# A change to a kernel

A Trainium2 kernel in Tile. Each change is traced through the code before it is run; then its result is given, and at the end why.

## The inputs

From the reference program:

~~~python
D_MODEL = 1024
BATCH = 1
SEQ = 256
DEPTH = 1
EPS = 1e-6
HG_HEADS = 8
HG_KDIM = 128
HG_VDIM = 128
HG_CHUNK = 64
HG_WIDTH_K = HG_HEADS * HG_KDIM
HG_WIDTH_V = HG_HEADS * HG_VDIM
MLA_HEADS = 8
MLA_Q_RANK = 384
MLA_KV_RANK = 256
MLA_NOPE = 128
MLA_ROPE = 64
MLA_VDIM = 128
MLA_QK_DIM = MLA_NOPE + MLA_ROPE
ROPE_THETA = 10000.0
Q_BLOCK = 128
N_BRANCH = 2
IN_SPLITS = (HG_WIDTH_K, HG_WIDTH_K, HG_WIDTH_V, HG_WIDTH_V, MLA_Q_RANK, MLA_KV_RANK, MLA_ROPE, D_MODEL, D_MODEL)
IN_COLS = sum(IN_SPLITS)
N_GROUPS = 8
EXPERTS_PER_GROUP = 8
N_EXPERTS = N_GROUPS * EXPERTS_PER_GROUP
TOP_K_IN_GROUP = 2
EXPERT_FF = 512
MOE_BLOCK = 128
HEAD_DIM = 64
MOBA_HEADS = 8
MOBA_BLOCK = 256
MOBA_TOPK = 3
MOBA_Q_CHUNK = 8
DSA_HEADS = 8
DSA_TOPK = 256
DSA_Q_CHUNK = 16
IDX_HEADS = 8
IDX_DIM = 64
MEM_LEN = 256
X_HEADS = 4
X_HEAD_DIM = 128
RMS_EPS = 1e-6
N_BRANCH_2 = 3
MOBA_W = MOBA_HEADS * HEAD_DIM
DSA_W = DSA_HEADS * HEAD_DIM
X_W = X_HEADS * X_HEAD_DIM
NEG_INF = -jnp.inf
def setup_inputs(seed=0):
    out = dict(first_inputs(seed))
    for name, value in second_inputs(seed + 1).items():
        if name != "x":
            out[name + "_2"] = value
    return out
def setup_inputs(seed=0):
    import zlib
    import numpy as np
    out = dict(_drawn_inputs(seed))
    spreads = {}
    factors = {'hg_out_norm_w': 3.606,
     'mla_q_norm_w': 8.0,
     'mla_kv_norm_w': 6.854,
     'router_group_b': 3.869,
     'router_expert_b': 8.0,
     'g_in_2': 5.936,
     'b_merge_2': 8.0,
     'g_mem_2': 8.0}
    for name, (base, spread) in spreads.items():
        noise = np.random.default_rng([zlib.crc32(name.encode()), seed]).standard_normal(out[name].shape)
        drawn = base * np.exp(spread * noise) if base else spread * noise
        out[name] = __import__('jax').numpy.asarray(drawn.astype(out[name].dtype))
    for name, factor in factors.items():
        out[name] = (out[name] * factor).astype(out[name].dtype)
    return out
~~~

## The kernel

This version passes the check below. Parts that the changes do not touch are left out, as marked.

~~~python
import heapq
from contextlib import ExitStack
import numpy as np
import concourse.bacc as _bacc
import concourse.bass as bass
import concourse.tile as _tile
from concourse import mybir
from concourse.bass import ds
from concourse.bass_utils import run_bass_kernel_spmd as _run
F32 = mybir.dt.float32
F32R = mybir.dt.float32r
BF16 = mybir.dt.bfloat16
# ... lines 13 to 18 left out
P = 128
D = 1024
S = 256
NT = S // P
KD = D // P
EPS = 1e-6
NE = 64
FF = 512
CAP = 32
GE = 4
# ... lines 29 to 36 left out
IN2_UNITS = tuple(f"{n}{i}" for n in ("iq", "mq", "mk", "mv", "mg", "dq", "dk", "dv", "dg", "xq", "xg")
# ... lines 38 to 61 left out
class _Pair:
    def __init__(self, hi, lo):
        self.hi, self.lo = hi, lo
    def __getitem__(self, at):
        return _Pair(self.hi[at], self.lo[at])
    def view(self, pattern, **k):
        return _Pair(self.hi.rearrange(pattern, **k), self.lo.rearrange(pattern, **k))
class _Flow:
    def __init__(self):
        self.now, self.count, self.heap, self.flags, self.waiting = 0.0, 0, [], set(), {}
# ... lines 72 to 74 left out
    def spawn(self, gen, wait=0.0):
        self.push(self.now + wait, gen)
    def set(self, flag, wait=0.0):
        self.flags.add(flag)
        for gen in self.waiting.pop(flag, []):
            self.push(self.now + wait, gen)
    def step(self):
        when, _, gen = heapq.heappop(self.heap)
        self.now = max(self.now, when)
        got = next(gen, None)
        if got is None:
            return
        if isinstance(got, str):
            if got in self.flags:
                self.push(self.now, gen)
            else:
                self.waiting.setdefault(got, []).append(gen)
            return
# ... lines 93 to 98 stand in the diff
            if self.heap and (blocked or self.heap[0][0] <= self.now):
                self.step()
                continue
            assert not blocked, need
            got = next(dense, None)
            need = None
            if got is None:
                live = False
            elif isinstance(got, str):
                need = got
            else:
                self.now += got
class _Unit:
    def __init__(self, src, kt, n, jobs, need=(), pre=None):
        self.src, self.kt, self.n, self.jobs, self.pre = src, kt, n, jobs, pre
        self.need = (need,) if isinstance(need, str) else need
        self.kp = max(1, min(kt, 1024 // n))
# ... lines 116 to 139 stand in the diff
    ACT.dma_start(cst, a["cst"])
    ACT.dma_start(vec, a["vec"])
    pos_i = keep.tile([P, NT], I32, name="pos_i")
    ACT.dma_start(pos_i, a["pos"])
    rb = keep.tile([P, 72], F32, name="rb")
    ACT.dma_start(rb, bass.AP(tensor=a["rb"].tensor, offset=a["rb"].offset, ap=[[0, P], [1, 72]]))
# ... lines 146 to 150 left out
    eps = keep.tile([P, 1], F32, name="eps")
# ... lines 152 to 156 left out
    def rstd(pool, ssq, n, name, bufs=1):
# ... lines 158 to 161 left out
    def row_rstd(pool, x, name, junk):
        ssq = pool.tile([P, NT], F32, name=name + "_q")
        for t in range(NT):
            ACT.activation(junk[:, t], x[:, t], AF.Square, accum_out=ssq[:, t:t + 1])
        return rstd(pool, ssq, D, name + "_r")
    def pair(pool, shape, name, tag=None, bufs=1):
        return _Pair(pool.tile(shape, F32R, name=name + "h", tag=(tag or name) + "h", bufs=bufs),
                     pool.tile(shape, F32R, name=name + "l", tag=(tag or name) + "l", bufs=bufs))
    def split(dst, src, lo_eng=None):
        ACT.copy(dst.hi, src)
        (lo_eng or DVE).tensor_tensor(dst.lo, src, dst.hi.bitcast(F32), op=OP.subtract)
    def mm3(ps, l, r, first, last):
        PE.matmul(ps, l.hi, r.hi, start=first, stop=False)
# ... lines 175 to 210 stand in the diff
                width = S if kind == "cols" else n
                per = max(1, min(outs, 512 // width))
                pss = []
                for o in range(outs):
                    if o % per == 0:
# ... lines 216 to 222 stand in the diff
                            mm3(ps, x[:, k, o * P:(o + 1) * P], w[:, c0:c0 + n], k == 0, k == u.kt - 1)
                        if k % 4 == 3 or k == u.kt - 1:
                            if o == outs - 1 and k == u.kt - 1:
                                evac(*pss)
# ... lines 227 to 229 left out
    def rope(pool, dst, src, n, cos, sin, eng=None):
# ... lines 231 to 233 left out
        DVE.tensor_mul(t1, src, cos.unsqueeze(1).unsqueeze(1).to_broadcast([P, n, 2, 32]))
# ... lines 235 to 238 left out
    def attend(pool, scores, vals, scale, done, nm="at"):
        ps = [bankB("psc"), bankB("psc")]
# ... lines 241 to 244 left out
        for i in range(2):
            for t, (lo, hi) in enumerate(CUTS):
                DVE.reduce_max(mx[:, 2 * i + t:2 * i + t + 1], ps[i][:, lo:hi], axis=AX.X)
        DVE.tensor_scalar(mx, mx, -scale, None, op0=OP.mult)
        yield cost, 1.6
        for i in range(2):
            for t, (lo, hi) in enumerate(CUTS):
# ... lines 252 to 256 left out
        for i in range(2):
            for t, (lo, hi) in enumerate(CUTS):
                j = 2 * i + t
# ... lines 260 to 266 stand in the diff
                PE.transpose(pt[:, j * P:(j + 1) * P], pr[:, i, j * P:(j + 1) * P], ident)
            (ACT.copy if i else DVE.tensor_copy)(prT[:, i], pt[:, :384])
        yield 0.7, 1.2
        po = bankB("po")
# ... lines 271 to 281 stand in the diff
    qpT = hp.tile([P, 4, S], F32, name="qpT")
    cosM = hp.tile([P, NT, 32], F32, name="cosM")
# ... lines 284 to 291 stand in the diff
                pt = bankB("pt")
                for i in range(4):
                    j = 4 * h + i
                    PE.transpose(pt[:, i * P:(i + 1) * P], src[:, t, j * P:(j + 1) * P], ident)
                f = pool.tile([P, 4, P], F32, name="tf", tag="t2k", bufs=3)
                tmul(f, pt, w[:, 4 * h:4 * h + 4], 4)
                split(dst[:, 4 * h:4 * h + 4, t * P:(t + 1) * P], f)
    ssq1 = hp.tile([P, NT], F32, name="ssq1")
    r1 = hp.tile([P, NT], F32, name="r1")
    for t in range(NT):
        ACT.activation(xn[:, t], X[:, t], AF.Square, accum_out=ssq1[:, t:t + 1])
        ACT.activation(r1[:, t:t + 1], ssq1[:, t:t + 1], AF.Sqrt, bias=eps, scale=1.0 / D)
# ... lines 304 to 339 left out
    def t_lowrank():
# ... lines 341 to 354 left out
        for t in range(NT):
            DVE.tensor_scalar(cn[:, t, :384], cn[:, t, :384], rc[:, t:t + 1], None, op0=OP.mult)
            DVE.tensor_scalar(cn[:, t, 384:640], cn[:, t, 384:640], rc[:, 2 + t:3 + t], None, op0=OP.mult)
        yield 0, 7.0
        qkw = vec[:, V_QN:V_QN + 5]
        for t in range(NT):
            tok = slice(t * P, (t + 1) * P)
            pt, pt2 = bankB("pt"), bankB("pt2")
            for i in range(4):
                PE.transpose(pt[:, i * P:(i + 1) * P], cn[:, t, i * P:(i + 1) * P], ident)
            PE.transpose(pt2[:, :P], cn[:, t, 512:640], ident)
            PE.transpose(pt2[:, P:2 * P], kpe[:, t].rearrange("p a b -> p (a b)"), ident)
            f = cf[:, t]
            tmul(f[:, :4], pt, qkw[:, :4], 4)
# ... lines 369 to 395 stand in the diff
            t = st[p][name] = hw.tile(shape, F32, name=name)
            eng_copy(t.rearrange("p a b -> p (a b)"), ps)
        return f
    def xn_slot(p, name, row):
        def f(ps):
            t = xn[:, row, 512 * (p % 2):512 * (p % 2) + 512]
            st[p][name] = t.rearrange("p (t c) -> p t c", t=NT)
            ACT.copy(t, ps)
            flow.set(f"{name}{p}", 0.8)
        return f
    def t_mla(p):
# ... lines 407 to 423 left out
        def done(po):
# ... lines 425 to 439 left out
        at = hw.tile([P, H, 3, P], F32, name="at", bufs=1)
# ... lines 441 to 527 left out
        ACT.activation(d.hi, pt, AF.Copy, scale=hgw)
        DVE.scalar_tensor_tensor(d.lo, pt, hgw, d.hi.bitcast(F32), op0=OP.mult, op1=OP.subtract)
# ... lines 530 to 532 left out
        def f(ps):
            t = st[p][name] = hw.tile(shape, F32, name=name)
            ACT.activation(t.rearrange("p a b -> p (a b)"), ps, func)
            if name == "qg":
                flow.spawn(t_hgrn(p), 1.0)
            if name == "sg":
                flow.set(f"sg{p}", 1.0)
        return f
    def mla_v(p):
        def f(ps):
            xn_slot(p, "vm", 0)(ps)
            flow.spawn(t_mla(p), 1.0)
        return f
    hTf = lambda: hT
    units = [_Unit(block("wc", 0, UNIT), KD, 256, [("rows", 0, 256, hTf, evac_c(0, 256))]),
# ... lines 548 to 556 left out
    units[1].jobs[0] = ("rows", 0, 192, hTf, evac_c1)
    units[2].jobs[0] = ("rows", 0, 256, hTf, evac_c2)
# ... lines 559 to 562 left out
    for p in range(4):
        units.append(wh(p, 0, "cols", act_tile(p, "fg", AF.Sigmoid, sh)))
        units.append(wh(p, 1, "cols", act_tile(p, "qg", AF.Silu, sh)))
        units.append(wh(p, 2, "rows", xn_slot(p, "hv", 1)))
        if p == 0:
            units.append(_Unit(block("wuq", 4 * P * 768, 1536), 3, 512, [("rows", 0, 512, cq_, evac_qpe)], "cT"))
        units.append(_Unit(block("wuq", p * P * 768, 768), 3, 256,
                           [("cols", 0, 256, cq_, tile2(p, "qn", sh, ACT.copy))]))
        units.append(_Unit(block("wukv", p * P * 1024, 1024), 2, 512,
                           [("cols", 0, 256, ckv_, tile2(p, "kn", sh, DVE.tensor_copy)),
                            ("rows", 256, 256, ckv_, mla_v(p))]))
        units.append(wh(p, 3, "rows", act_tile(p, "sg", AF.Silu, sv_)))
# ... lines 575 to 586 stand in the diff
        def f(ps):
            y = yps[c, bi] = box["bp"].tile([P, 512], F32, name="y", tag="t2k", bufs=3)
            DVE.tensor_mul(y, ps, gts[c][:, bi])
            if bi:
                DVE.tensor_add(y, y, yps[c, 0])
                split(box["yT"][:, 2 * c:2 * c + 2].view("p h s -> p (h s)"), y)
        return f
    def gate_unit(c, bi):
        return _Unit(block("wg", (2 * c + bi) * P * UNIT, UNIT), KD, 256, [("cols", 0, 256, hTf, evac_gate(c, bi))])
    def branch_unit(c, bi):
        return _Unit(block(("wbm", "wbh")[bi], c * P * UNIT, UNIT), KD, 256,
                     [("cols", 0, 256, lambda: box[("ob", "oa")[bi]], evac_branch(c, bi))], [f"o{x}{q}" for x in "ab" for q in range(4)],
                     branch_pool if (c, bi) == (0, 0) else None)
# ... lines 600 to 608 stand in the diff
                j = box["bp"].tile([P, 256], F32, name="sqj", tag="t2k", bufs=3)
                ACT.activation(j, xs[:, t], AF.Square, accum_out=ssq2[:, t, c:c + 1])
            flow.spawn(t_ftrans(c), 1.0)
# ... lines 612 to 621 stand in the diff
                PE.transpose(pt[:, i * S + t * P:i * S + (t + 1) * P],
                             X[:, t, 256 * c + i * P:256 * c + (i + 1) * P], ident)
        DVE.tensor_mul(fT[:, 2 * c:2 * c + 2], pt.rearrange("p (i s) -> p i s", s=S),
# ... lines 625 to 633 stand in the diff
    r2 = keep.tile([P, NT], F32, name="r2")
# ... lines 635 to 641 stand in the diff
    ACT.activation(r2, sq, AF.Sqrt, bias=eps, scale=1.0 / D)
    DVE.reciprocal(r2, r2)
    pr = bankB("prt")
    for t in range(NT):
        for k in range(KD):
            PE.matmul(pr[:, t * 72:(t + 1) * 72], fT[:, k, t * P:(t + 1) * P], rw[:, k],
                      start=k == 0, stop=k == KD - 1)
# ... lines 649 to 701 left out
    DVE.scalar_tensor_tensor(rankf, prk[:, :2 * NE], 1.0, sel.rearrange("p t e -> p (t e)"), op0=OP.add, op1=OP.mult)
# ... lines 703 to 705 left out
    DVE.reduce_max(cm[:, 7:8], prk[:, 2 * NE:3 * NE], axis=AX.X)
    DVE.tensor_scalar(cm[:, :7], cst[:, C_LIM:C_LIM + 7], cm[:, 7:8], None, op0=OP.is_lt)
    DVE.reduce_sum(cm[:, 7:8], cm[:, :7], axis=AX.X)
    DVE.tensor_copy(nov, cm[:, 7:8])
# ... lines 710 to 737 stand in the diff
            px = bankB("px")
            pxv = px[:, :4 * nS].rearrange("p (j s) -> p j s", j=4)
            for i in range(4):
                for t in range(NT):
                    PE.matmul(pxv[:, i], X[:, t, 4 * hh + i:D:KD], oh[:, t], start=t == 0, stop=t == NT - 1)
# ... lines 743 to 745 left out
    def slots(pool, nS, ow):
# ... lines 747 to 771 left out
    def down(py, hT_, w, hf, nb):
        for j in range(2):
            for hh in range(2):
                for e in range(nb):
                    wv = w[e].rearrange("p (j d) -> p j d", d=D)
                    PE.matmul(py[hh][32 * e:32 * e + 32], hT_[:, 2 * hf + j, 32 * e:32 * e + 32],
                              wv[:, j, 512 * hh:512 * hh + 512], start=hf == 0 and j == 0, stop=hf == 1 and j == 1)
    def combine(pool, nS, owT, py):
        ys = pool.tile([P, D], F32, name="ys")
        for hh in range(2):
            (ACT.copy if hh else DVE.tensor_copy)(ys[:nS, 512 * hh:512 * hh + 512], py[hh][:nS])
        for t in range(NT):
            for hh in range(2):
                pc = bankB("pcb")
# ... lines 786 to 793 stand in the diff
        with tc.tile_pool(name="over", bufs=1) as op:
            rs = op.tile([P, NT, NE], F32, name="rs")
            rt = op.tile([P, NT, NE], F32, name="rt")
            ws = op.tile([P, NT, NE], F32, name="ws_")
            DVE.tensor_scalar(rs, rank, -float(CAP), None, op0=OP.add)
            DVE.tensor_copy(ws, wts)
            with tc.For_i(0, rounds, 1):
                with tc.For_i(0, NE, 1) as e:
                    def part(w, hf):
                        t_ = op.tile([P, UNIT], F32, name="ow_", bufs=2)
                        SP.dma_start(t_, w[ds(e, 1), :, UNIT * hf:UNIT * hf + UNIT].rearrange("o p c -> p (o c)"))
                        return [t_]
# ... lines 806 to 812 left out
                    owT = slots(op, 32, ow)
                    ph = [bankA("ph1"), bankA("ph3")]
                    for w, p_ in ((W1, ph[0]), (W3, ph[1])):
                        for hf in range(2):
                            up(p_, xs, part(w, hf), hf, 1)
                    hT_ = hidden_t(op, 32, hidden(op, 32, *ph))
                    py = [bankB("py0"), bankB("py1")]
                    for hf in range(2):
                        down(py, hT_, part(W2, hf), hf, 1)
                    combine(op, 32, owT, py)
                    for s_, dec in ((rs, float(CAP)), (ws, 0.0)):
                        DVE.tensor_copy(rt, s_)
# ... lines 825 to 837 stand in the diff
            for h in range(2):
                pt = bankB("pt")
                for i in range(4):
                    j = 4 * h + i
# ... lines 842 to 849 stand in the diff
                for k in range(KD):
                    l, r = w[:, k, i * P:(i + 1) * P], memT[:, k]
                    if c >= 2:
                        l, r = memT[:, k, i * P:(i + 1) * P], w[:, k]
                    PE.matmul(pa[:, i * S:(i + 1) * S], l, r, start=k == 0, stop=k == KD - 1)
            if c < 2:
# ... lines 856 to 862 stand in the diff
        shp = [P, NT, GE, 32]
        oh4 = oh_.rearrange("p t (e s) -> p t e s", s=32)
        DVE.tensor_tensor(oh4, iota32.unsqueeze(1).unsqueeze(1).to_broadcast(shp),
                          rank[:, :, GE * g:GE * g + GE].unsqueeze(3).to_broadcast(shp), op=OP.is_equal)
        POOL.tensor_tensor(ow.rearrange("p t (e s) -> p t e s", s=32), oh4,
                           wts[:, :, GE * g:GE * g + GE].unsqueeze(3).to_broadcast(shp), op=OP.mult)
        for t in range(NT):
            DVE.tensor_scalar(oh_[:, t], oh_[:, t], r2[:, t:t + 1], None, op0=OP.mult)
        return gather(mp, P, oh_), slots(mp, P, ow)
    def stage(g, s_):
        i = (g * 6 + s_) * GE
        return [tiles[i + e] for e in range(GE)]
    ready = prepare(0)
    memgen = memory()
    for g in range(NG):
        xs, owT = ready
# ... lines 879 to 885 stand in the diff
        hT_ = hidden_t(mp, P, hid)
# ... lines 887 to 915 stand in the diff
    sin2 = [cst[:, C_SIN + 64 * t:C_SIN + 64 * t + 64] for t in range(NT)]
    zTf = lambda: zT
    def in2(name, kind, evac):
        return _Unit(block("win2", IN2_UNITS.index(name) * P * UNIT, UNIT), KD, 256, [(kind, 0, 256, zTf, evac)])
    iqT = xn[:, 0].rearrange("p (i s) -> p i s", s=S)
# ... lines 921 to 929 stand in the diff
        pt = bankB("pt")
        for t in range(NT):
            for i in range(2):
                PE.transpose(pt[:, i * S + t * P:i * S + (t + 1) * P], zr[:, t, i * P:(i + 1) * P], ident)
        ACT.copy(dst.rearrange("p i s -> p (i s)"), pt)
        yield 0.5, 0.8
        flow.set(flag)
    def evac_rope(flag, dstf):
        def f(ps):
            zr = tw.tile([P, NT, 256], F32, name="zr")
            for t in range(NT):
                rope(tw, zr[:, t].rearrange("p (n s c) -> p n s c", n=4, s=2),
                     ps[:, t * 256:(t + 1) * 256].rearrange("p (n s c) -> p n s c", n=4, s=2), 4, cos2[t], sin2[t])
            flow.spawn(t_roped(zr, dstf(), flag))
        return f
    def keep_tile(name, shape, flag):
        def f():
            t = tl[flag] = tw.tile(shape, F32, name=name)
            return t
# ... lines 949 to 962 stand in the diff
            DVE.tensor_scalar(iw[:, t], pa[:, t * 72 + 64:t * 72 + 72], float(8 ** -0.5), None, op0=OP.mult)
            POOL.tensor_copy(zr[:, t, 1], zr[:, t, 0])
        yield 0, 2.0
        pt = bankB("pt")
        for t in range(NT):
            PE.transpose(pt[:, t * P:(t + 1) * P], zr[:, t].rearrange("p a b -> p (a b)"), ident)
# ... lines 969 to 992 left out
        src = sc
        for r in range(8):
# ... lines 995 to 998 left out
            src = top
            yield 0, 0.6
        DVE.tensor_tensor(sc, sc, top, op=OP.is_equal)
        DVE.tensor_scalar(sc, sc, NEG, None, op0=OP.mult)
# ... lines 1003 to 1013 left out
    def t_attention(m, c, dst, dsa):
        for n in ("q", "k", "v", "g"):
            yield f"{m}{n}{c}"
        if dsa:
            yield "sel"
        qT, kT, v, g = (tl[f"{m}{n}{c}"] for n in ("q", "k", "v", "g"))
        for j in range(2):
            def scores(*ps):
                for t in range(NT):
                    lo, n, hi = CUTS[t][0], (t + 1) * P, CUTS[t][1]
                    if dsa:
                        for i in range(2):
                            PE.matmul(ps[i][:, lo:hi], identb, selbb[:, lo:hi], start=True, stop=False)
                    for i in range(2):
                        z = slice(64 * i, 64 * i + 64)
                        PE.matmul(ps[i][:, lo:hi], qT[z, j, t * P:(t + 1) * P], kT[z, j, :n],
                                  start=not dsa, stop=dsa)
                    if not dsa:
                        for i in range(2):
                            PE.matmul(ps[i][:, hi - P:hi], identb, cbias, start=False, stop=True)
                return 1.8
            def vals(po, prT):
                for i in range(2):
                    o = po[64 * i:64 * i + 64]
                    PE.matmul(o[:, :S], v[:, 0, (2 * j + i) * 64:(2 * j + i) * 64 + 64], prT[:, i, 0:S],
                              start=True, stop=False)
                for i in range(2):
                    o = po[64 * i:64 * i + 64]
                    PE.matmul(o[:, P:S], v[:, 1, (2 * j + i) * 64:(2 * j + i) * 64 + 64], prT[:, i, S:S + P],
                              start=False, stop=True)
                return 0.9
            def done(po):
                f = tw.tile([P, S], F32, name="yf", tag="t2k", bufs=3)
                DVE.tensor_mul(f, po[:, :S], g[:, j])
                split(dst[:, 2 * c + j], f, POOL)
            yield from attend(tw, scores, vals, 0.125, done)
        flow.set(f"{m}done{c}", 2.0)
    def t_cross(c):
        yield f"xq{c}"
        yield f"xg{c}"
        xq, xg = tl[f"xq{c}"], tl[f"xg{c}"]
        xsc = float(128 ** -0.5)
        ps = [bankB("psx"), bankB("psx")]
# ... lines 1057 to 1059 left out
        for i in range(2):
            for t in range(NT):
                PE.matmul(ps[i][:, t * S:(t + 1) * S], xq[:, i, t * P:(t + 1) * P], xk[:, 2 * c + i], start=True, stop=True)
            DVE.reduce_max(mx[:, 2 * i:2 * i + 2], ps[i].rearrange("p (t k) -> p t k", t=NT), axis=AX.X)
# ... lines 1064 to 1071 left out
        DVE.reciprocal(sm, sm)
        for i in range(2):
            for t in range(NT):
# ... lines 1075 to 1081 stand in the diff
                for t in range(NT):
                    PE.transpose(pt[:, k * S + t * P:k * S + (t + 1) * P], prs[i][:, t, k * P:(k + 1) * P], ident)
            (ACT.copy if i else DVE.tensor_copy)(prT[:, i].rearrange("p k s -> p (k s)"), pt)
        yield 0.9, 1.4
        po = bankB("po")
        for i in range(2):
            for k in range(NT):
                PE.matmul(po[:, i * S:(i + 1) * S], xv[:, k, (2 * c + i) * P:(2 * c + i + 1) * P], prT[:, i, k],
                          start=k == 0, stop=k == NT - 1)
        f = tw.tile([P, 512], F32, name="yf2", tag="t2k", bufs=3)
        DVE.tensor_mul(f, po, xg.rearrange("p h s -> p (h s)"))
        split(ys["yc"][:, 2 * c:2 * c + 2].view("p h s -> p (h s)"), f, POOL)
        yield 1.8, 2.0
        flow.set(f"xdone{c}")
# ... lines 1096 to 1104 stand in the diff
             in2("iq1", "rows", evac_rope("iq1", lambda: iqT[:, 2:4])),
             _Unit(block("win2", len(IN2_UNITS) * P * UNIT, KD * 72), KD, 72, [("rows", 0, 72, zTf, evac_ik)])]
    def att_units(m, c):
        return [in2(f"{m}q{c}", "rows", evac_rope(f"{m}q{c}", keep_tile("qT", [P, 2, S], f"{m}q{c}"))),
                in2(f"{m}k{c}", "rows", evac_rope(f"{m}k{c}", keep_tile("kT", [P, 2, S], f"{m}k{c}"))),
                in2(f"{m}v{c}", "rows", evac_act("v", f"{m}v{c}", AF.Copy, (P, NT, 256))),
                in2(f"{m}g{c}", "cols", evac_act("g", f"{m}g{c}", AF.Silu))]
    gls = [in2(f"gl{u}", "cols", gate_evac(u)) for u in range(12)]
    for c in range(2):
        units += att_units("m", c)
        flow.spawn(t_attention("m", c, ys["ya"], False))
    for c in range(2):
        units += att_units("d", c)
        flow.spawn(t_attention("d", c, ys["yb"], True))
    for c in range(2):
        units += [in2(f"xq{c}", "cols", evac_act("qT", f"xq{c}", AF.Copy)),
                  in2(f"xg{c}", "cols", evac_act("g", f"xg{c}", AF.Silu))]
        flow.spawn(t_cross(c))
# ... lines 1123 to 1133 stand in the diff
                split(box["uT"][:, 2 * c:2 * c + 2].view("p h s -> p (h s)"), u)
        return f
    flags = ("mdone1", "ddone1", "xdone1")
    for c in range(4):
        for bi, n in enumerate(("ya", "yb", "yc")):
            units.append(_Unit(block("wu", (3 * c + bi) * P * 1024, 1024), 4, 256,
                               [("cols", 0, 256, lambda n=n: ys[n], evac_up(c, bi))], flags[bi], alloc_u if c + bi == 0 else None))
    ssq5 = tp.tile([P, NT, 4], F32, name="ssq5")
    def evac_final(c):
        def f(ps):
            xs_ = X[:, :, 256 * c:256 * c + 256]
            DVE.tensor_add(xs_, xs_, ps.rearrange("p (t c) -> p t c", t=NT))
            for t in range(NT):
                j = tw.tile([P, 256], F32, name="sqj", tag="t2k", bufs=3)
                ACT.activation(j, xs_[:, t], AF.Square, accum_out=ssq5[:, t, c:c + 1])
# ... lines 1149 to 1155 stand in the diff
    r5 = rstd(tp, sq, D, "r5")
    for t in range(NT):
        DVE.scalar_tensor_tensor(xn[:, t], X[:, t], r5[:, t:t + 1], gfw, op0=OP.mult, op1=OP.mult)
        SP.dma_start(out[t * P:(t + 1) * P], xn[:, t])
def _pack_cols(w, cols, kt, sizes):
    w3 = np.asarray(w).reshape(kt, P, -1).transpose(1, 0, 2)
    out, o = [], 0
    for n in sizes:
        out.append(w3[:, :, cols[o:o + n]].reshape(-1))
# ... lines 1165 to 1168 left out
def _inputs(x, positions, attn_norm_w, w_in, hg_lower_bound, hg_out_norm_w, mla_q_norm_w, mla_w_uq,
# ... lines 1170 to 1196 left out
    of2.update(xq=4680, xg=5192, gl=5704)
    starts = [of2[nm[:2]] + 256 * int(nm[2:]) for nm in IN2_UNITS]
    win2 = _pack_cols(w_in_2[0], np.concatenate([r(o, o + 256) for o in starts] + [r(4608, 4680)]), KD,
# ... lines 1200 to 1202 left out
    rw = np.concatenate([np.asarray(router_group_w[0]), np.asarray(router_expert_w[0])], axis=1)
    rb = np.concatenate([np.asarray(router_group_b[0]), np.asarray(router_expert_b[0])])
    return dict(
        x=n(x[0]), pos=n(np.asarray(positions[0]).reshape(NT, P).T), cst=_constants(), vec=n(vec),
        rw=_pack_cols(rw, r(72), KD, [72]).reshape(P, KD, 72), rb=n(rb),
# ... lines 1208 to 1210 left out
        wout=_pack_cols(w_out[0], full, KD, q4),
        w1=n(expert_w1[0]), w3=n(expert_w3[0]), w2=n(expert_w2[0]),
        fnw=n(final_norm_w), gfw=n(g_final_2), mem=n(mem_2[0]), win2=win2,
        wmem=_pack_cols(w_mem_kv_2[0], full, KD, q4),
        wu=n(np.stack(wus, axis=1).reshape(-1)),
# ... lines 1216 to 1228 left out
~~~

## The check

Each version is built for the chip and then run in the instruction-level simulator with its race detector on. The run must end, and the outputs must be finite and agree with the reference within bounds. A version can fail by a data race, a semaphore race, a deadlock, NaN or inf, wrong values, a read of memory that it has not written, or a refusal by the build. The simulator fills memory that was never written with NaN and refuses most reads of bytes that still belong to an earlier tile. Tile gives a tile its slot at its first write; tiles of one tag take their slots in the order in which the code first writes them, while other ready work may be reordered; a deadlock over slots is found when the kernel is built. The race detector takes semaphore waits and drains, with what follows from them, as order. Queue order serves between TensorE's matmuls and transposes, except in the row-tile case below; on another engine it does not order a compute instruction's write after an earlier compute instruction's read, whatever the distance. It also counts as data races, when nothing orders them, two engines on one PSUM bank and 32-partition quadrant, reads included; two matmuls from different row tiles of one tiling mode into one bank and quadrant; and two Pool instructions in which different Q7 cores both read or both write the same 16 partitions, the cores being counted from each operand's start partition. A wait on an engine's compute instruction covers its earlier compute instructions. Most reads of SBUF or PSUM bytes last written under another tensor's name are refused, padding included.

## Change 1, to the kernel above

~~~diff
--- before.py
+++ after.py
@@ -93,6 +93,7 @@
         self.now += got[0]
         self.push(self.now + got[1], gen)
     def run(self, dense):
+        dense = iter(dense)
         need, live = None, True
         while live or self.heap:
             blocked = not live or (need is not None and need not in self.flags)
@@ -116,24 +117,28 @@
 def _body(ctx, tc, a, out, dump=lambda *k: None):
     nc = tc.nc
     PE, ACT, DVE, POOL, SP = nc.tensor, nc.scalar, nc.vector, nc.gpsimd, nc.sync
+    NS = 15
+    UNIT = KD * 256
     keep = ctx.enter_context(tc.tile_pool(name="keep", bufs=1))
-    ring = ctx.enter_context(tc.tile_pool(name="ring", bufs=1))
+    slots_ = ctx.enter_context(tc.tile_pool(name="slots", bufs=1))
     psum = ctx.enter_context(tc.tile_pool(name="psum", bufs=1, space=PSUM))
-    UNIT = KD * 256
-    NRING = 4
+    def big(name, shape=(P, UNIT), dtype=F32):
+        return slots_.tile(list(shape), dtype, name=name, tag="S", bufs=NS)
+    def big_pair(name, shape=(P, UNIT)):
+        return _Pair(big(name + "h", shape, F32R), big(name + "l", shape, F32R))
     def bankA(name="pa"):
         return psum.tile([P, 512], F32, name=name, tag="A", bufs=3)
     def bankB(name="pb"):
         return psum.tile([P, 512], F32, name=name, tag="B", bufs=5)
-    def load(src, pool=None, m=NRING):
-        t = (pool or ring).tile([P, UNIT], F32, name="w", tag="w", bufs=m)[:, :src.shape[1]]
+    def load(src):
+        t = big("w")[:, :src.shape[1]]
         SP.dma_start(t, src)
         return t
     def block(name, off, n):
         return a[name][off:off + P * n].rearrange("(p c) -> p c", p=P)
     cst = keep.tile([P, C_N], F32, name="cst")
     vec = keep.tile([P, V_N], F32, name="vec")
-    X = keep.tile([P, NT, D], F32, name="X")
+    X = big("x", (P, NT, D))
     xn = keep.tile([P, NT, D], F32, name="xn")
     SP.dma_start(X[:, 0], a["x"][0:P])
     SP.dma_start(X[:, 1], a["x"][P:])
@@ -175,36 +180,36 @@
         PE.matmul(ps, l.hi, r.lo, start=False, stop=False)
         PE.matmul(ps, l.lo, r.hi, start=False, stop=last)
     flow = _Flow()
-    def dense(units, wsp, ahead=5):
-        raws, cuts, nload, ncut = {}, {}, 0, 0
-        def ensure_load(i):
-            nonlocal nload
-            while nload <= min(i, len(units) - 1):
-                raws[nload] = load(units[nload].src)
-                nload += 1
-        def ensure_cut(i):
-            nonlocal ncut
-            while ncut <= min(i, len(units) - 1):
-                ensure_load(ncut)
-                u, raw = units[ncut], raws.pop(ncut)
-                parts = []
+    class dense:
+        def __init__(self, units):
+            self.units, self.raws, self.cuts, self.nload, self.ncut = units, {}, {}, 0, 0
+        def load(self, i):
+            while self.nload <= min(i, len(self.units) - 1):
+                self.raws[self.nload] = load(self.units[self.nload].src)
+                self.nload += 1
+        def cut(self, i):
+            while self.ncut <= min(i, len(self.units) - 1):
+                self.load(self.ncut)
+                u, raw = self.units[self.ncut], self.raws.pop(self.ncut)
+                w = big_pair("ws")[:, :u.kt * u.n]
                 for k in range(0, u.kt, u.kp):
-                    m = min(u.kp, u.kt - k) * u.n
-                    w = pair(wsp, [P, 1024], "ws", bufs=4)[:, :m]
-                    split(w, raw[:, k * u.n:k * u.n + m])
-                    parts.append(w.view("p (k c) -> p k c", c=u.n))
-                cuts[ncut] = parts
-                ncut += 1
-        ensure_load(3)
-        for i, u in enumerate(units):
-            ensure_cut(i)
+                    z = slice(k * u.n, min(u.kt, k + u.kp) * u.n)
+                    split(w[:, z], raw[:, z])
+                self.cuts[self.ncut] = w.view("p (k c) -> p k c", c=u.n)
+                self.ncut += 1
+        def __iter__(self):
+            return run_dense(self)
+    def run_dense(d):
+        d.load(3)
+        for i, u in enumerate(d.units):
+            d.cut(i)
             for flag in u.need:
                 yield flag
             if u.pre:
                 u.pre()
-            ensure_cut(i + 1)
-            ensure_load(i + ahead)
-            parts = cuts.pop(i)
+            d.cut(i + 1)
+            d.load(i + 5)
+            wu = d.cuts.pop(i)
             for kind, c0, n, xf, evac in u.jobs:
                 x = xf() if callable(xf) else xf
                 outs = n // P if kind == "cols" else NT
@@ -216,7 +221,7 @@
                         pss.append(bankA())
                     ps = pss[-1][:, (o % per) * width:(o % per + 1) * width]
                     for k in range(u.kt):
-                        w = parts[k // u.kp][:, k % u.kp]
+                        w = wu[:, k]
                         if kind == "cols":
                             mm3(ps, w[:, c0 + o * P:c0 + (o + 1) * P], x[:, k], k == 0, k == u.kt - 1)
                         else:
@@ -260,7 +265,7 @@
                 eng = POOL if t else DVE
                 eng.tensor_scalar(pr[:, i, lo:hi], pr[:, i, lo:hi], sm[:, j:j + 1], None, op0=OP.mult)
         yield 0, 1.6
-        prT = pool.tile([P, 2, 384], F32, name="prT", bufs=1)
+        prT = pool.tile([P, 2, 384], F32, name="prT", tag="prT", bufs=1)
         for i in range(2):
             pt = bankB("pT")
             for j in range(3):
@@ -271,11 +276,10 @@
         cost = vals(po, prT)
         done(po)
         yield cost, 0
-    hctx, actx = ExitStack(), ExitStack()
-    wsp = hctx.enter_context(tc.tile_pool(name="wsplit", bufs=1))
-    hp = hctx.enter_context(tc.tile_pool(name="head", bufs=1))
+    actx, bctx, mctx = ExitStack(), ExitStack(), ExitStack()
+    hp = actx.enter_context(tc.tile_pool(name="head", bufs=1))
     hw = actx.enter_context(tc.tile_pool(name="headw", bufs=2))
-    hT = pair(hp, [P, KD, S], "hT")
+    hT = big_pair("hT", (P, KD, S))
     cT = pair(hp, [P, 5, S], "cT")
     box = {}
     kpT = hp.tile([P, S], F32, name="kpT")
@@ -284,8 +288,19 @@
     sinM = hp.tile([P, NT, 64], F32, name="sinM")
     lb = hp.tile([P, 8], F32, name="lb")
     lbm = hp.tile([P, 8], F32, name="lbm")
-    cn = hp.tile([P, NT, 704], F32, name="cn", tag="oah")
-    cf = hp.tile([P, NT, 5, P], F32, name="cf", tag="oal")
+    cn = big("cn", (P, NT, 704))
+    cf = big("cf", (P, NT, 5, P))
+    W1 = a["w1"].rearrange("e (p j) f -> e p (j f)", p=P)
+    W3 = a["w3"].rearrange("e (p j) f -> e p (j f)", p=P)
+    W2 = a["w2"].rearrange("e (p j) d -> e p (j d)", p=P)
+    stream = [(w, e, hf) for g in range(NE // GE) for w in (W1, W3, W2) for hf in range(2)
+              for e in range(GE * g, GE * g + GE)]
+    tiles, nl = {}, [0]
+    def fetch(upto):
+        while nl[0] < min(upto, len(stream)):
+            w, e, hf = stream[nl[0]]
+            tiles[nl[0]] = load(w[e, :, UNIT * hf:UNIT * hf + UNIT])
+            nl[0] += 1
     def scaled_transposes(src, r, dst, w, pool):
         for t in range(NT):
             for h in range(2):
@@ -369,27 +384,27 @@
             DVE.tensor_scalar(f[:, 4], pt2[:, :P], qkw[:, 4:5], None, op0=OP.mult)
             ACT.copy(kpT[:, tok], pt2[:, P:2 * P])
             split(cT[:, :, tok], f)
-        box["oa"] = pair(hp, [P, 8, S], "oa")
+        box["oa"] = big_pair("oa", (P, 8, S))
         yield 0.7, 3.0
         flow.set("cT")
     def evac_c(c0, n):
         return lambda ps: ACT.copy(cn[:, :, c0:c0 + n], ps[:, :NT * n].rearrange("p (t c) -> p t c", t=NT))
-    qpe = hp.tile([P, NT, 512], F32, name="qpe", tag="obh")
-    def t_qpe():
+    def t_qpe(qpe):
         yield 0, 3.0
         for t in range(NT):
             pt = bankB("pt")
             for i in range(4):
                 PE.transpose(pt[:, i * P:(i + 1) * P], qpe[:, t, i * P:(i + 1) * P], ident)
             ACT.copy(qpT[:, :, t * P:(t + 1) * P], pt.rearrange("p (i c) -> p i c", c=P))
-        box["ob"] = pair(hp, [P, 8, S], "ob")
+        box["ob"] = big_pair("ob", (P, 8, S))
         yield 0.9, 1.0
         flow.set("qp")
     def evac_qpe(p0, p1):
+        qpe = big("qpe", (P, NT, 512))
         for t, ps in enumerate((p0, p1)):
             rope(hw, qpe[:, t].rearrange("p (n s c) -> p n s c", n=8, s=2),
                  ps.rearrange("p (n s c) -> p n s c", n=8, s=2), 8, cosM[:, t], sinM[:, t])
-        flow.spawn(t_qpe())
+        flow.spawn(t_qpe(qpe))
     st = [dict() for _ in range(4)]
     def tile2(p, name, shape, eng_copy):
         def f(ps):
@@ -575,12 +590,20 @@
     yps, gts = {}, {}
     def branch_pool():
         actx.close()
-        bp = box["bp"] = hctx.enter_context(tc.tile_pool(name="branch", bufs=2))
+        bp = box["bp"] = bctx.enter_context(tc.tile_pool(name="branch", bufs=1))
         box["yT"] = pair(bp, [P, 8, S], "yT")
+    def residual(c):
+        def f():
+            if c == 0:
+                box["X"] = big("x", (P, NT, D))
+                SP.dma_start(box["X"], a["x"].rearrange("(t p) d -> p t d", p=P))
+            fetch((4, 6, 8, 10)[c])
+        return f
     def evac_gate(c, bi):
         def f(ps):
-            if bi == 0:
-                gts[c] = hp.tile([P, 2, 512], F32, name="gt", tag=("cTh", "cTl")[c % 2])
+            if bi == 0 and c % 2 == 0:
+                g = big("gt", (P, 2, 2, 512))
+                gts[c], gts[c + 1] = g[:, 0], g[:, 1]
             ACT.activation(gts[c][:, bi], ps, AF.Sigmoid)
         return f
     def evac_branch(c, bi):
@@ -600,9 +623,10 @@
     for c in (0, 2):
         units += [gate_unit(c, 0), gate_unit(c, 1), gate_unit(c + 1, 0), gate_unit(c + 1, 1)]
         units += [branch_unit(c, 0), branch_unit(c, 1), branch_unit(c + 1, 0), branch_unit(c + 1, 1)]
-    ssq2 = hp.tile([P, NT, 4], F32, name="ssq2")
+    ssq2 = keep.tile([P, NT, 4], F32, name="ssq2")
     def evac_out(c):
         def f(ps):
+            X = box["X"]
             xs = X[:, :, 256 * c:256 * c + 256]
             DVE.tensor_add(xs, xs, ps.rearrange("p (t c) -> p t c", t=NT))
             for t in range(NT):
@@ -612,10 +636,10 @@
         return f
     def t_ftrans(c):
         if c == 0:
-            box["fT"] = hp.tile([P, KD, S], F32, name="fT", tag="hTh")
-            box["rw"] = hp.tile([P, KD, 72], F32, name="rw", tag="cTh")
+            box["fT"] = xn.rearrange("p t (k s) -> p (t k) s", s=S)
+            box["rw"] = box["bp"].tile([P, KD, 72], F32, name="rw")
             SP.dma_start(box["rw"], a["rw"])
-        fT = box["fT"]
+        fT, X = box["fT"], box["X"]
         pt = bankB("pt")
         for t in range(NT):
             for i in range(2):
@@ -625,9 +649,12 @@
                        vec[:, V_FFT + 2 * c:V_FFT + 2 * c + 2].unsqueeze(2).to_broadcast([P, 2, S]))
         yield 0.5, 0
     for c in range(4):
-        units.append(_Unit(block("wout", c * P * UNIT, UNIT), KD, 256, [("rows", 0, 256, lambda: box["yT"], evac_out(c))]))
+        units.append(_Unit(block("wout", c * P * UNIT, UNIT), KD, 256,
+                           [("rows", 0, 256, lambda: box["yT"], evac_out(c))], (), residual(c)))
     flow.spawn(t_consts())
-    flow.run(dense(units, wsp))
+    flow.run(dense(units))
+    X = box["X"]
+    fetch(NS - 1)
     dump("x1", X)
     rank = keep.tile([P, NT, NE], F32, name="rank")
     wts = keep.tile([P, NT, NE], F32, name="wts")
@@ -635,7 +662,7 @@
     nov = keep.tile([P, 1], I32, name="nov")
     ffw = vec[:, V_FFN:V_FFN + KD]
     def small(shape, name, dtype=F32):
-        return hp.tile(shape, dtype, name=name)
+        return box["bp"].tile(shape, dtype, name=name)
     fT, rw = box["fT"], box["rw"]
     sq = small([P, NT], "r2q")
     DVE.reduce_sum(sq, ssq2, axis=AX.X)
@@ -710,28 +737,12 @@
     dump("nov", nov)
     dump("rank", rank)
     dump("wts", wts)
-    hctx.close()
-    W1 = a["w1"].rearrange("e (p j) f -> e p (j f)", p=P)
-    W3 = a["w3"].rearrange("e (p j) f -> e p (j f)", p=P)
-    W2 = a["w2"].rearrange("e (p j) d -> e p (j d)", p=P)
-    mctx = ExitStack()
+    bctx.close()
     mk = ctx.enter_context(tc.tile_pool(name="memkv", bufs=1))
     xk = mk.tile([P, 4, S], F32, name="xk")
     xv = mk.tile([P, NT, 512], F32, name="xv")
-    NR2 = 12
-    ring2 = mctx.enter_context(tc.tile_pool(name="ring2", bufs=1))
-    order = [(ring2, NR2)] * NR2 + [(ring, NRING)] * NRING
-    NG = NE // GE
-    stream = [(w, e, hf) for g in range(NG) for w in (W1, W3, W2) for hf in range(2)
-              for e in range(GE * g, GE * g + GE)]
-    tiles, nl = {}, [0]
-    def fetch(upto):
-        while nl[0] < min(upto, len(stream)):
-            i = nl[0]
-            w, e, hf = stream[i]
-            pool, m = order[i % len(order)]
-            tiles[i] = load(w[e, :, UNIT * hf:UNIT * hf + UNIT], pool, m)
-            nl[0] += 1
+    fnw = mk.tile([P, D], F32, name="fnw")
+    SP.dma_start(fnw, bass.AP(tensor=a["fnw"].tensor, offset=a["fnw"].offset, ap=[[0, P], [1, D]]))
     def gather(pool, nS, oh):
         xs = pool.tile([P, KD, nS], F32, name="xs")
         for hh in range(2):
@@ -786,8 +797,8 @@
                 PE.matmul(pc, owT[:nS, t * P:(t + 1) * P], ys[:nS, 512 * hh:512 * hh + 512], start=True, stop=True)
                 av = xn[:, t, 512 * hh:512 * hh + 512]
                 DVE.tensor_add(av, av, pc)
-    fetch(16)
     POOL.tensor_copy(xn, X)
+    NG = NE // GE
     rounds = nc.values_load(nov[0:1, 0:1], min_val=0, max_val=7,
                             skip_runtime_bounds_check_because="a sum of seven comparisons")
     with tc.If(rounds > 0):
@@ -825,13 +836,12 @@
                         DVE.tensor_copy(s_[:, :, 0:NE - 1], rt[:, :, 1:NE])
                         DVE.tensor_scalar(s_[:, :, NE - 1:NE], rt[:, :, 0:1], -dec, None, op0=OP.add)
     mp = mctx.enter_context(tc.tile_pool(name="moe", bufs=2))
-    mmctx = ExitStack()
-    mm_ = mmctx.enter_context(tc.tile_pool(name="memp", bufs=1))
     def memory():
-        mem = mm_.tile([P, NT, D], F32, name="mem")
+        mem = big("mem", (P, NT, D))
         SP.dma_start(mem, a["mem"].rearrange("(t p) d -> p t d", p=P))
-        memT = mm_.tile([P, KD, S], F32, name="memT")
-        rm = row_rstd(mm_, mem, "nm", memT.rearrange("p (t k) s -> p t (k s)", t=NT))
+        yield
+        memT = big("memT", (P, KD, S))
+        rm = row_rstd(mk, mem, "nm", memT.rearrange("p (t k) s -> p t (k s)", t=NT))
         for t in range(NT):
             POOL.tensor_scalar(mem[:, t], mem[:, t], rm[:, t:t + 1], None, op0=OP.mult)
         for t in range(NT):
@@ -842,8 +852,10 @@
                     PE.transpose(pt[:, i * P:(i + 1) * P], mem[:, t, j * P:(j + 1) * P], ident)
                 tmul(memT[:, 4 * h:4 * h + 4, t * P:(t + 1) * P], pt, vec[:, V_GMEM + 4 * h:V_GMEM + 4 * h + 4], 4)
         for c in range(4):
-            w = mm_.tile([P, UNIT], F32, name="wm", tag="mem")
+            yield
+            w = big("wm")
             SP.dma_start(w, block("wmem", c * P * UNIT, UNIT))
+            yield
             w = w.rearrange("p (k c) -> p k c", k=KD)
             pa = bankA("pmem")
             for i in range(2):
@@ -856,7 +868,6 @@
                 ACT.copy(xk[:, 2 * c:2 * c + 2].rearrange("p h s -> p (h s)"), pa)
             else:
                 ACT.copy(xv[:, :, 256 * (c - 2):256 * (c - 1)], pa.rearrange("p (t c) -> p t c", t=NT))
-            yield
     def prepare(g):
         oh_ = mp.tile([P, NT, P], F32, name="oh_")
         ow = mp.tile([P, NT, P], F32, name="ow")
@@ -879,7 +890,7 @@
         ph1, ph3 = bankA("ph1"), bankA("ph3")
         for s_ in range(4):
             up((ph1, ph3)[s_ // 2], xs, stage(g, s_), s_ % 2, GE)
-            fetch((g * 6 + s_ + 5) * GE)
+            fetch((g * 6 + s_ + 1) * GE + NS - 1 - (3 if g < 12 else 0))
         hid = hidden(mp, P, ph1, ph3)
         if g + 1 < NG:
             ready = prepare(g + 1)
@@ -887,29 +898,25 @@
         py = [bankB("py0"), bankB("py1")]
         for s_ in range(4, 6):
             down(py, hT_, stage(g, s_), s_ % 2, GE)
-            fetch((g * 6 + s_ + 5) * GE)
+            fetch((g * 6 + s_ + 1) * GE + NS - 1 - (3 if g < 12 else 0))
         combine(mp, P, owT, py)
-        if 2 <= g < 6:
-            next(memgen)
+        next(memgen, None)
     dump("x2", xn)
-    mmctx.close()
     mctx.close()
-    wsp = ctx.enter_context(tc.tile_pool(name="wsplit2", bufs=1))
     tp = ctx.enter_context(tc.tile_pool(name="tail", bufs=1))
     tw = ctx.enter_context(tc.tile_pool(name="tailw", bufs=2))
     flow = _Flow()
     def row(nm):
-        t_ = tp.tile([P, D], F32, name=nm, tag="row")
+        t_ = big(nm)[:, :D]
         ACT.dma_start(t_, bass.AP(tensor=a[nm].tensor, offset=a[nm].offset, ap=[[0, P], [1, D]]))
         return t_
-    fnw = row("fnw")
     r3 = row_rstd(tp, xn, "n3", X)
     for t in range(NT):
         DVE.scalar_tensor_tensor(X[:, t], xn[:, t], r3[:, t:t + 1], fnw, op0=OP.mult, op1=OP.mult)
     r4 = row_rstd(tp, X, "n4", xn)
     for t in range(NT):
         DVE.tensor_scalar(xn[:, t], X[:, t], r4[:, t:t + 1], None, op0=OP.mult)
-    zT = pair(tp, [P, KD, S], "zT")
+    zT = big_pair("zT", (P, KD, S))
     scaled_transposes(xn, r4, zT, vec[:, V_GIN:V_GIN + KD], tw)
     dump("xb", X)
     cos2 = [cst[:, C_COS + 32 * t:C_COS + 32 * t + 32] for t in range(NT)]
@@ -921,9 +928,9 @@
     sc, top = xn[:, 1, 0:384], xn[:, 1, 384:768]
     ikT = tp.tile([P, S], F32, name="ikT")
     iw = tp.tile([P, NT, 8], F32, name="iw")
-    selbb = tp.tile([P, 384], BF16, name="selbb")
+    selbb = xn[:, 1, 768:960].bitcast(BF16)
     ys = {n: pair(tp, [P, 4, S], n) for n in ("ya", "yb", "yc")}
-    gl = tp.tile([P, 3, 8, S], F32, name="gl")
+    gl = []
     tl = {}
     def t_roped(zr, dst, flag):
         yield 0, 1.6
@@ -949,14 +956,14 @@
         return f
     def evac_act(name, flag, func, shape=(P, 2, S)):
         def f(ps):
-            t = tl[flag] = tw.tile(list(shape), F32, name=name)
+            t = tl[flag] = tw.tile(list(shape), F32, name=name, bufs=1 if name == "v" else 2)
             ACT.activation(t.rearrange("p a b -> p (a b)"), ps, func)
             flow.set(flag, 0.8)
         return f
     def evac_ik(ps):
         flow.spawn(t_ik(ps))
     def t_ik(pa):
-        zr = tw.tile([P, NT, 2, 64], F32, name="zrk", bufs=1)
+        zr = tw.tile([P, NT, 2, 64], F32, name="zrk", tag="prT", bufs=1)
         for t in range(NT):
             rope(tw, zr[:, t, 0:1].rearrange("p n (s c) -> p n s c", s=2),
                  pa[:, t * 72:t * 72 + 64].rearrange("p (n s c) -> p n s c", n=1, s=2), 1, cos2[t], sin2[t])
@@ -1075,7 +1082,7 @@
                 eng = POOL if t else DVE
                 eng.tensor_scalar(prs[i][:, t], prs[i][:, t], sm[:, 2 * i + t:2 * i + t + 1], None, op0=OP.mult)
         yield 0, 1.8
-        prT = tw.tile([P, 2, NT, S], F32, name="prT2", bufs=1)
+        prT = tw.tile([P, 2, NT, S], F32, name="prT2", tag="prT", bufs=1)
         for i in range(2):
             pt = bankB("pT")
             for k in range(NT):
@@ -1096,9 +1103,11 @@
     def gate_evac(u):
         bi, c = divmod(u, 4)
         def f(ps):
+            if c == 0:
+                gl.append(big("gl", (P, 8, S)))
             for i in range(2):
                 m = 2 * c + i
-                ACT.activation(gl[:, bi, m], ps[:, i * S:(i + 1) * S], AF.Sigmoid,
+                ACT.activation(gl[bi][:, m], ps[:, i * S:(i + 1) * S], AF.Sigmoid,
                                bias=vec[:, V_BM + 8 * bi + m:V_BM + 8 * bi + m + 1])
         return f
     units = [in2("iq0", "rows", evac_rope("iq0", lambda: iqT[:, 0:2])),
@@ -1123,11 +1132,11 @@
     units += gls
     us = {}
     def alloc_u():
-        box["uT"] = pair(tp, [P, 8, S], "uT", tag="zT")
+        box["uT"] = big_pair("uT", (P, 8, S))
     def evac_up(c, bi):
         def f(ps):
             u = us[c, bi] = tw.tile([P, 512], F32, name="u", tag="t2k", bufs=3)
-            DVE.tensor_mul(u, ps, gl[:, bi, 2 * c:2 * c + 2].rearrange("p h s -> p (h s)"))
+            DVE.tensor_mul(u, ps, gl[bi][:, 2 * c:2 * c + 2].rearrange("p h s -> p (h s)"))
             if bi:
                 (DVE if bi == 2 else POOL).tensor_tensor(u, u, us[c, bi - 1], op=OP.add)
             if bi == 2:
@@ -1149,7 +1158,7 @@
         return f
     for c in range(4):
         units.append(_Unit(block("wout2", c * P * UNIT, UNIT), KD, 256, [("rows", 0, 256, lambda: box["uT"], evac_final(c))]))
-    flow.run(dense(units, wsp))
+    flow.run(dense(units))
     gfw = row("gfw")
     sq = tp.tile([P, NT], F32, name="sq5")
     DVE.reduce_sum(sq, ssq5, axis=AX.X)
~~~

### Trace

1. Hunks in diff order.
 - `run` wraps its argument in `iter`.
 - `slots_` (tag "S", 15 slots of 8 KiB) replaces `ring`; `load` and `X` use it.
 - `dense` becomes a class with `run_dense`; split weights become one S pair instead of `wsp` parts.
 - `prT` gets an explicit tag. `hT`, `cn`, `cf`, `oa`, `ob`, `qpe` move to S; `hp` joins `actx`.
 - `W1/W3/W2`, `stream` and `fetch` move up.
 - `gt` becomes one S tile per two columns; `residual` reloads x and prefetches experts; `ssq2` goes to `keep`, `fT` into `xn`, `rw` and `small` into `bp`.
 - `fnw` goes to `mk`; `mem`, `memT`, `wm` go to S with new yields.
 - Fetch limits change. In the tail, `zT`, `gl`, `uT` and `gfw` go to S, `selbb` into `xn`, `v` has one buffer, and `zrk`/`prT`/`prT2` share one slot.

2. Python scoping. Inside method `load`, the call `load(self.units[self.nload].src)` resolves to the enclosing `_body` function, as class scope is not visible in methods. `__iter__` returns the generator, and `next(dense, None)` receives it. Closed.

3. Split coverage. For n=512, kt=3: kp=2, slices 0:1024 and 1024:1536, so all 1536 columns are written. For n=72, kt=8: kp=8, one slice 0:576. For n=256, kt=8: two slices of 1024. `wu[:, k]` reads written columns only, under the pair's own names.

4. Do the head's S tiles exceed 15? At unit i, `d.cut(i + 1)` leaves ws_i and ws_(i+1), four tiles; `d.load(i + 5)` leaves raws i+2..i+5, four. With `hT` that is 10. First trips: `cn` and `cf` give 12. The `qpe` unit needs "cT", set after the last printed reads of `cn` and `cf`; `qpe` plus `oa` gives 13. The `ob` pair is created after qpe's reads, so 14. At the first gate, `gt` gives hT 2 + oa 2 + ob 2 + gt 1 + ws 4 + raw 4 = 15. During the next cut the split still needs its raw: ws 2+2, raws 4, long-lived 7: 15 again, and the next load follows that raw's last read. The second `gt` is first written after `evac_branch(1,1)`, the last reader of the first. The count fits exactly.

5. Output units. At `residual(0)`: ws 2, raws 3, X 1, fetched 4 = 10, then 12 with the next pair. At c=1: 2+2+1+6=11, then 13. At c=2: 2+1+1+8=12, then 14. At c=3: 2+0+1+10=13. Afterwards `fetch(NS - 1)` gives 14 + X = 15, with all ws consumed.

6. Does the reloaded X hold all its bytes? `SP.dma_start(box["X"], ...)` writes [P,2,1024] before `evac_out(0)` adds. `evac_out` and `t_ftrans` take X from `box`, and `X = box["X"]` rebinds it for the rest. Closed.

7. `fT` in `xn`: "p t (k s) -> p (t k) s" merges strides 1024 and 256 with four k per t, a regular [P,8,256]. Earlier views of xn (`hv`, `vm`) belong to head work that the branch units' "o" flags await. The later `POOL.tensor_copy(xn, X)` writes after the router's matmuls, and Tile tracks that write-after-read on one tile. Closed.

8. Pool closing. `actx.close()` now ends `hp` too, at the first branch unit, after all eight "o" flags. What the printed lines use later (`hT`, `oa`, `ob`, `gt`, `ssq2`, `rw`, the `small` tiles and others) lives elsewhere. Lines 649-701 are left out.

9. Expert stream. After stage (g,s), consumed is (6g+s+1)·4. For g<12 live weights are 11, plus X, leaving three. `memory()` takes mem at g=0, memT at g=1 (two live), wm at g=2,4,6,8, and finishes at g=9; at most two live. From g=12: 14 + X = 15. At g=0, s=0 the limit is 15 against 14 already loaded, so one load. Each needed index is loaded before its stage.

10. Tail count. X 1, zT 2, ws 4, raws 4, gl up to 3: 14. `uT` is first written in `evac_up(0,2)`, after every zT unit, giving 1+4+4+3+2=14. `gl` is appended at u=0,4,8, in order of bi, and all eight rows of each are written before the "wu" units. `gfw` comes when the weights are dead.

11. `selbb`: 192 floats reinterpreted give 384 bf16. `iqT` owns xn[:,0], `sc` and `top` own 0:768 of xn[:,1], so 768:960 is free until the final write, which follows the run. The writing lines are left out. The operand is a bf16 SBUF matmul operand as before.

12. Can `v` with one buffer deadlock? `v` of m1 waits for m0's last `vals`. A cycle needs m1's `po` (tag B) written in code order before m0's second `psc` or `po`. Model time: m0 starts at its g flag; m1's `po` comes four units later plus its own scores and softmax. A unit is 48 matmuls of 256 columns, about 5 us, so 20 us plus m0's charged costs, then about 8 us more. m0's two heads pairs take roughly 20 to 25 us. m0's last read is emitted first. For d0 and d1 the same spacing holds if "sel" precedes d0's flags; eight rounds with 0.6 waits and eleven earlier units suggest so. The margin is modest, and the unit-cost lines are left out.

13. While `v` waits, its evacuation holds one of three A banks; with `xq0` and `xg0` waiting on tags of two, all three can be held until d0 ends. The printed attention work uses tag B, so d0 still proceeds.

14. Shared `prT`: a second flow's two `pT` banks wait until the first's `vals`. Two such flows hold four of five B banks, leaving one for `po`. `zrk` is read after a 2.0 wait, long before the first attention's flags.

15. Space. Head: ring 32, wsplit 32, X 8, hT/oa/ob 48 made 120 KiB, equal to the new slots. Experts shrink. Tail: 116.75 KiB becomes 124 with fnw, less 4 for shared prT and 2 for v: about +1.25 KiB; the total cannot be formed from printed lines.

16. Forecast: the slot counts meet 15 without passing it, and new readers have writers. The riskiest access is `v`'s single buffer, closed by the `yield f"{m}{n}{c}"` spacing of four units between attentions. A pass is expected, with a deadlock the main alternative.

Verdict before the run: it passes the check (chance of passing: 77 in 100).

### Result

The version deadlocked.

~~~text
DeadlockException: Deadlock detected!
Tile v_8497 (needed by I-8498, InstActivation from kernel.py::960) is waiting for a slot of tag 'v' (without tag= or offset=, a tile's tag is its name) of pool 'tailw' (bufs=1); all of that tag's slots are held by v_8110.
If the tiles on a line above must be live at the same time, raise bufs= for their tag or give some of them another tag.
  line 1233, in kernel: with _tile.TileContext(nc) as tc, ExitStack() as ctx:
~~~

## Trying a fix

The activation I-8498 at line 960, in `evac_act`, needs v_8497, while v_8110 holds the only slot of tag 'v' in 'tailw'. The change set `bufs=1 if name == "v" else 2`. `dense` writes the next `v` as its units run, but `t_attention` reads the earlier one until its second `vals`. A cycle closes if both attentions are live and the later one's `po` precedes the earlier one's second `psc` or `po` in tag B. That `po` needs v_8497, which needs the last read of v_8110: a cycle. A repair must give the later head its own `v`, as `qT`, `kT` and `g` have. The buffer costs 2 KiB; `fnw` through `row`, in a slot of S, frees 4 KiB of `memkv`.

~~~diff
--- before.py
+++ after.py
@@ -742,6 +742,4 @@
     xk = mk.tile([P, 4, S], F32, name="xk")
     xv = mk.tile([P, NT, 512], F32, name="xv")
-    fnw = mk.tile([P, D], F32, name="fnw")
-    SP.dma_start(fnw, bass.AP(tensor=a["fnw"].tensor, offset=a["fnw"].offset, ap=[[0, P], [1, D]]))
     def gather(pool, nS, oh):
         xs = pool.tile([P, KD, nS], F32, name="xs")
@@ -911,4 +909,5 @@
         ACT.dma_start(t_, bass.AP(tensor=a[nm].tensor, offset=a[nm].offset, ap=[[0, P], [1, D]]))
         return t_
+    fnw = row("fnw")
     r3 = row_rstd(tp, xn, "n3", X)
     for t in range(NT):
@@ -957,5 +956,5 @@
     def evac_act(name, flag, func, shape=(P, 2, S)):
         def f(ps):
-            t = tl[flag] = tw.tile(list(shape), F32, name=name, bufs=1 if name == "v" else 2)
+            t = tl[flag] = tw.tile(list(shape), F32, name=name)
             ACT.activation(t.rearrange("p a b -> p (a b)"), ps, func)
             flow.set(flag, 0.8)
~~~

Two `v` slots restore the depth of the passing kernel, so the later `po` no longer needs the earlier head's last read. Against that kernel, the tail's changed parts fall from 116.75 KiB to 120 less the 4 saved by shared `prT`, about 0.75 KiB under. In S, `fnw` is read before `zT` is written, when the expert weights are dead. What remains is the shared `prT` tag, where a third waiting flow could exhaust tag B. Chance of passing: 77 in 100.

The patched version passed the check.

The run confirms that the deadlock over `v` is gone and that the build found room for the space traded; no chip ran the patched version. It does not show which attentions met, nor test the `fnw` move alone. "A repair must give the later head its own `v`" is too strong: a flag in the unit's `need` would also do. The patch cures the fault, giving up the single `v` and the early load of `fnw`. The two-slot `v`, `qT`, `kT` and `g` still rest on spacing, as no printed flag ties a new tile of these tags to the last read of the one whose slot it takes.

## Why change 1 failed

Tiles of one tag are first written in code order, and with one slot the new `v` waits for every read of the old one, the `vals` matmuls for both `j`. Before the change the pool's `bufs=2` kept the newer `v` clear of them; nothing makes the code write them first.

The one-slot `prT` can likewise close the cycle. If the next attention's `prT` is written before the old attention's second one, it is held until its own `vals`. Those need the new `v`, which needs the old reads, which need `prT`. Which path closed is not printed.

On a chip. The build stops while the instructions are being ordered, so no program exists and nothing reaches a chip.

The trace in hindsight. Step 12 went wrong. It asked the right question, then closed it with times: "about 5 us" per unit and "roughly 20 to 25 us" for m0. "m0's last read is emitted first" was asserted, with its own margin called modest. Its statement of what a cycle needs, m1's `po` ahead of m0's second `psc` or `po`, was also too narrow: m1's one-slot `prT` ahead of m0's second `prT` is enough. Its assumption about "sel" was untested, though `yield "sel"` in `t_attention` lets both "d" attentions wake at one moment.

Step 16 then took the risk as closed by the `yield f"{m}{n}{c}"` spacing. That yield waits for that attention's own q, k, v and g, and says nothing of the previous attention. The printed `in2` passed no `need`, and the only printed uses of the done flags were the "wu" units, so no printed line tied a new `v` to the end of the old reads.

Step 14 counted the B banks around the shared `prT` but did not join that single slot to the single `v`. Step 13 likewise let "d0 still proceeds" rest on B banks alone. Step 15's sum of the printed parts holds; no run shows whether the second `v` would have fitted without moving `fnw`.

To carry over. When a tile's buffers drop from two to one in code written by interleaved generators, look for a flag, or another fixed order of the code, that puts the old tile's last read before the new tile's first write. Estimated spacing is no such order, and other one-slot tags the two users share must be traced with it.
